# A change to a kernel

A Trainium2 kernel in Tile. Each change is traced through the code before it is run; then its result is given, and at the end why.

## The inputs

From the reference program:

~~~python
D_MODEL = 2048
BATCH = 1
SEQ = 1024
DEPTH = 1
N_MIXERS = 4
MIX_WIDTH = D_MODEL
RMS_EPS = 1e-6
NEG_INF = -1e30
S5_GROUP = 16
S5_GROUPS = MIX_WIDTH // S5_GROUP
S5_STATE = 64
S5_DT_MIN = 1e-3
S5_DT_MAX = 1e-1
DIFF_HEADS = 16
DIFF_HEAD_DIM = MIX_WIDTH // (2 * DIFF_HEADS)
Q_BLOCK = 128
MOBA_HEADS = 16
MOBA_HEAD_DIM = MIX_WIDTH // MOBA_HEADS
MOBA_BLOCK = 256
MOBA_TOPK = 3
MOBA_Q_CHUNK = 16
SWA_Q_HEADS = 32
SWA_KV_HEADS = 4
SWA_HEAD_DIM = MIX_WIDTH // SWA_Q_HEADS
SWA_WINDOW = 128
kernel_name = 'hybrid_s5_diff_moba_swa_trunk'
_drawn_inputs = setup_inputs
def setup_inputs(seed: int = 0) -> dict:
    key = jax.random.key(seed)
    ks = jax.random.split(key, 32)
    f32 = jnp.float32
    d, e = D_MODEL, MIX_WIDTH
    n_a, n_b, n_c, n_d = (_n_layers_of(0), _n_layers_of(1), _n_layers_of(2), _n_layers_of(3))
    g, p, c = S5_GROUPS, S5_STATE, S5_GROUP
    def nrm(k, shape, scale):
        return jax.random.normal(k, shape, f32) * scale
    swa_cols = SWA_Q_HEADS * SWA_HEAD_DIM + 2 * SWA_KV_HEADS * SWA_HEAD_DIM + e
    n_idx = jnp.arange(p, dtype=f32)
    return {
        'x': nrm(ks[0], (BATCH, SEQ, d), 1.0),
        'pre_norm': 1.0 + nrm(ks[1], (DEPTH, d), 0.02),
        'post_norm': 1.0 + nrm(ks[2], (DEPTH, d), 0.02),
        's5_w_in': nrm(ks[3], (n_a, d, 2 * e), d ** -0.5),
        's5_a_re': -0.5 + nrm(ks[4], (n_a, g, p), 0.01),
        's5_a_im': math.pi * n_idx + nrm(ks[5], (n_a, g, p), 0.01),
        's5_log_dt': jax.random.uniform(ks[6], (n_a, g), f32, math.log(S5_DT_MIN), math.log(S5_DT_MAX)),
        's5_b_re': nrm(ks[7], (n_a, g, p, c), (2 * c) ** -0.5),
        's5_b_im': nrm(ks[8], (n_a, g, p, c), (2 * c) ** -0.5),
        's5_c_re': nrm(ks[9], (n_a, g, c, p), 0.5),
        's5_c_im': nrm(ks[10], (n_a, g, c, p), 0.5),
        's5_d': nrm(ks[11], (n_a, e), 1.0),
        's5_w_glu': nrm(ks[12], (n_a, e, e), e ** -0.5),
        's5_b_glu': nrm(ks[13], (n_a, e), 0.01),
        's5_w_out': nrm(ks[14], (n_a, e, d), e ** -0.5),
        'diff_w_in': nrm(ks[15], (n_b, d, 4 * e), d ** -0.5),
        'diff_lq1': nrm(ks[16], (n_b, DIFF_HEAD_DIM), 0.1),
        'diff_lk1': nrm(ks[17], (n_b, DIFF_HEAD_DIM), 0.1),
        'diff_lq2': nrm(ks[18], (n_b, DIFF_HEAD_DIM), 0.1),
        'diff_lk2': nrm(ks[19], (n_b, DIFF_HEAD_DIM), 0.1),
        'diff_subln': 1.0 + nrm(ks[20], (n_b, 2 * DIFF_HEAD_DIM), 0.02),
        'diff_w_out': nrm(ks[21], (n_b, e, d), e ** -0.5),
        'moba_w_in': nrm(ks[22], (n_c, d, 4 * e), d ** -0.5),
        'moba_w_out': nrm(ks[23], (n_c, e, d), e ** -0.5),
        'swa_w_in': nrm(ks[24], (n_d, d, swa_cols), d ** -0.5),
        'swa_sinks': nrm(ks[25], (n_d, SWA_Q_HEADS), 0.5),
        'swa_w_out': nrm(ks[26], (n_d, e, d), e ** -0.5),
    }
def setup_inputs(seed=0):
    import zlib
    import numpy as np
    out = dict(_drawn_inputs(seed))
    spreads = {}
    factors = {'post_norm': 3.904, 's5_a_re': 8.0, 's5_b_glu': 8.0}
    for name, (base, spread) in spreads.items():
        noise = np.random.default_rng([zlib.crc32(name.encode()), seed]).standard_normal(out[name].shape)
        drawn = base * np.exp(spread * noise) if base else spread * noise
        out[name] = jnp.asarray(drawn.astype(out[name].dtype))
    for name, factor in factors.items():
        out[name] = (out[name] * factor).astype(out[name].dtype)
    return out
~~~

## The kernel

This version passes the check below. Parts that the changes do not touch are left out, as marked.

~~~python
import math
from collections import deque
from contextlib import ExitStack
import concourse.bass as bass
import concourse.tile as tile
from concourse import mybir
from concourse._compat import with_exitstack
F32 = mybir.dt.float32
F32R = mybir.dt.float32r
I32 = mybir.dt.int32
AF = mybir.ActivationFunctionType
OP = mybir.AluOpType
AX = mybir.AxisListType
EPS = 1e-6
NS = 8
NK = 128
GC = 16
NP = 64
MAGIC = 1.5 * 2.0 ** 23
# ... lines 20 to 24 left out
def _exp(op, v, pool, out, x, shape):
# ... lines 26 to 31 left out
    op(v.tensor_scalar, n, xc, 1.44269504088896341, MAGIC, op0=OP.mult, op1=OP.add)
    op(v.tensor_scalar, n, n, -MAGIC, None, op0=OP.add)
# ... lines 34 to 45 left out
def _rsqrt(nc, pool, dst, var, tag, n=1, k=1.0, meanwhile=None):
# ... lines 47 to 50 left out
    if meanwhile is not None:
# ... lines 52 to 58 left out
def s5_trunk_kernel(ctx: ExitStack, tc: tile.TileContext, x, pre_norm, post_norm, w_in, a_re, a_im,
# ... lines 60 to 63 left out
    KT = D // 128
    G = D // GC
    HB = G // 4
    E2 = 2 * D
    x, out = x[0], out[0]
    w_in, w_glu, w_out = w_in[0], w_glu[0], w_out[0]
    consts = ctx.enter_context(tc.tile_pool(name="consts", bufs=1))
    actp = ctx.enter_context(tc.tile_pool(name="acts", bufs=4 * KT))
    wp = ctx.enter_context(tc.tile_pool(name="weights", bufs=3))
    ev = ctx.enter_context(tc.tile_pool(name="evac", bufs=3))
    ps = ctx.enter_context(tc.tile_pool(name="psum", bufs=4, space=bass.MemoryType.PSUM))
    dram = ctx.enter_context(tc.tile_pool(name="scratch", bufs=1, space=bass.MemoryType.DRAM))
    ctx.enter_context(tc.manual_schedule())
    def bank(tag):
        return ps.tile([128, 512], F32, tag=tag, name="ps_" + tag)
    assert KT == 16
    KH = KT // 2
    WTERM = {1: (1, 1), 2: (2, 1), 3: (2, 2), 4: "T4", 5: "T1", 6: "T2", 7: "T3"}
    ATERM = {1: "A11", 2: "A12", 3: "S4", 4: "A22", 5: "S1", 6: "S2", 7: "S3"}
    GLU_ORDER = (1, 6, 7, 4, 5, 3, 2)
    OUT_ORDER = (5, 1, 6, 7, 4, 3, 2)
    pieces = []
    units = [(0, (0,)), (1, (0,)), (0, (1,)), (1, (1,))] + [(t, (0, 1)) for t in range(2, 2 * KT)]
    for t, _ in units:
        for k0 in range(0, KT, 4):
            pieces.append(("in", t, k0))
    for kind, order in (("glu", GLU_ORDER), ("out", OUT_ORDER)):
        for m in order:
            for nb in range(2):
                for kt in range(KH):
                    pieces.append((kind, m, (nb, kt)))
    last = len(pieces) - KH
    raw_t, hi_t, lo_t = {}, {}, {}
    late = {}
    def quad(kind, q, kt, c0, cols=512):
        r, c = q
# ... lines 100 to 110 stand in the diff
            nc.sync.dma_start(rf.rearrange("p (k n) -> p k n", k=4), src)
            return
        nb, kt = b
        t = WTERM[a]
        if isinstance(t, tuple):
            nc.sync.dma_start(rf, quad(kind, t, kt, 512 * nb))
        elif (kind, t) in t_d:
            nc.sync.dma_start(rf, t_d[kind, t][kt][:, 512 * nb:512 * nb + 512])
        else:
            nc.sync.dma_start(rf, quad(kind, {"T3": (2, 2), "T4": (2, 1)}[t], kt, 512 * nb))
            o = late["act2"].tile([128, 512], F32, name="act2")
            nc.sync.dma_start(o, quad(kind, (1, 2), kt, 512 * nb) if t == "T3" else
                              t_d[kind, "T2"][kt][:, 512 * nb:512 * nb + 512])
            r.append(o)
    def split_piece(i):
        if i >= len(pieces) or i not in raw_t:
            return
        l, *more = raw_t.pop(i)
        lf = l.bitcast(F32)
# ... lines 130 to 141 stand in the diff
    kio = consts.tile([128, 128], F32)
    cmask = consts.tile([128, GC], F32)
    sgn = consts.tile([128, 1], F32)
    hpi = consts.tile([128, 1], F32)
    nc.gpsimd.iota(kio, pattern=[[1, 128]], base=0, channel_multiplier=-1,
                   allow_small_or_imprecise_dtypes=True)
    v.tensor_scalar(ident, kio, 0.0, None, op0=OP.is_equal)
    nc.gpsimd.iota(kio, pattern=[[1, 128]], base=0, channel_multiplier=0,
                   allow_small_or_imprecise_dtypes=True)
    v.tensor_tensor(cmask, ident[:, 0:16], ident[:, 32:48], op=OP.add)
    v.tensor_tensor(cmask, cmask, ident[:, 64:80], op=OP.add)
# ... lines 153 to 157 left out
    bhalf = consts.tile([128, KT], F32)
    dcol = consts.tile([128, HB], F32)
    tab2 = consts.tile([128, 3, G // 2], F32)
# ... lines 161 to 163 left out
    u_d = [dram.tile([NS, GC, 8, NK], F32, name=f"u_d{t}") for t in range(KT)]
    g_d = [dram.tile([8, GC, NS, NK], F32, name=f"g_d{t}") for t in range(KT)]
    z_d = [dram.tile([2, 128, 512], F32, name=f"z_d{t}") for t in range(KT)]
    t_d = {(kind, t): [dram.tile([128, 1024], F32, name=f"{kind}_{t}_{kt}") for kt in range(KH)]
           for kind, ts in (("glu", ("T1", "T2", "T3", "T4")), ("out", ("T1", "T2"))) for t in ts}
    gs_d = {t: [dram.tile([128, 512], F32, name=f"g_{t}_{kt}") for kt in range(KH)] for t in ("S1", "S2")}
    ys_d = {t: [dram.tile([128, 512], F32, name=f"y_{t}_{kt}") for kt in range(KH)] for t in ATERM.values()}
    NHP = 3
    hp_d = [dram.tile([128, 2, 128], F32, name=f"hp_d{i}") for i in range(NHP)]
    xk = x.rearrange("(k s) d -> s k d", s=NS)
    NQ = KT // 4
    p0 = ExitStack()
    keep = p0.enter_context(tc.tile_pool(name="keep", bufs=1))
    p0s = ExitStack()
    sm = p0s.enter_context(tc.tile_pool(name="small", bufs=1))
# ... lines 179 to 194 left out
    for s in range(4):
        for c in range(NQ):
            t = actp.tile([128, 512], F32, name="act")
            nc.sync.dma_start(t, xk[s][:, c * 512:(c + 1) * 512])
            xa[s, c] = t
    load_piece(0)
    for t, src in ((ldt, log_dt.rearrange("a g -> g a")), (lr, a_re[0]), (li, a_im[0])):
        nc.sync.dma_start(t, src)
    load_piece(1)
    load_piece(2)
    load_piece(3)
    for half in range(2):
        for kt in range(KT):
            hT[kt, half] = (actp.tile([128, 512], F32R, name="act"), actp.tile([128, 512], F32R, name="act"))
    p0x = ExitStack()
    xp = p0x.enter_context(tc.tile_pool(name="xload", bufs=4))
    def load_x(s):
        t = xp.tile([128, D], F32, name="x_t")
        nc.sync.dma_start(t, xk[s])
        for c in range(NQ):
            xa[s, c] = t[:, c * 512:(c + 1) * 512]
    sqa = ev.tile([128, 512], F32, name="ev_t", bufs=2)
# ... lines 217 to 224 left out
    def rstd_x(s0, n):
        c = slice(s0, s0 + n)
        v.tensor_reduce(var[:, c], ssq[:, c], axis=AX.X, op=OP.add)
        v.tensor_scalar(var[:, c], var[:, c], 1.0 / D, EPS, op0=OP.mult, op1=OP.add)
        _rsqrt(nc, sm, rstd[:, c], var[:, c], "xr%d" % n, n)
# ... lines 230 to 232 left out
    def scale_x(s, c):
        if (s + c) % 2 == 0:
            act.activation(xa[s, c], xa[s, c], AF.Copy, scale=rstd[:, s:s + 1])
        else:
            v.tensor_scalar(xa[s, c], xa[s, c], rstd[:, s:s + 1], None, op0=OP.mult)
    def trans_x(half, kt, bk=None, js=(0, 1, 2, 3)):
        if kt >= KT:
            return
        pb = bank("s") if bk is None else bk
        c, o = divmod(kt * 128, 512)
# ... lines 243 to 251 left out
        act.activation(h, pb, AF.Copy, scale=gain[:, kt:kt + 1])
        v.scalar_tensor_tensor(l, pb, gain[:, kt:kt + 1], h.bitcast(F32), op0=OP.mult, op1=OP.subtract)
    ops = deque()
    def chain(lst):
        def op(f, *a, **k):
            lst.append(lambda: f(*a, **k))
# ... lines 258 to 261 left out
    def merge(a, b):
        while a or b:
            for q in (a, b):
                if q:
                    ops.append(q.popleft())
# ... lines 267 to 280 left out
    op(gp.tensor_scalar, n_, th, 2.0 / math.pi, MAGIC, op0=OP.mult, op1=OP.add)
    op(gp.tensor_scalar, n_, n_, -MAGIC, None, op0=OP.add)
# ... lines 283 to 302 left out
    op(gp.tensor_scalar, m_, n_, 0.25, MAGIC, op0=OP.mult, op1=OP.add)
    op(gp.tensor_scalar, m_, m_, -MAGIC, None, op0=OP.add)
# ... lines 305 to 323 left out
    op(gp.tensor_tensor, ta[:, 0], ta[:, 0], tb[:, 0], op=OP.subtract)
# ... lines 325 to 336 left out
    op(gp.tensor_tensor, t3, t3, t4, op=OP.subtract)
# ... lines 338 to 343 left out
    op(gp.tensor_scalar, m_, tau, MAGIC, -MAGIC, op0=OP.add, op1=OP.add)
    op(gp.tensor_tensor, ch[:, 0], am, am, op=OP.mult)
    op(gp.tensor_tensor, tau, tau, m_, op=OP.subtract)
    op(gp.tensor_scalar, ch[:, 1], tau, 96.0, -96.0, op0=OP.add, op1=OP.add)
    op(gp.tensor_tensor, ch[:, 2], tau, ch[:, 1], op=OP.subtract)
# ... lines 349 to 351 left out
    for lo_, n in ((1, 1), (2, 2), (4, 4)):
# ... lines 353 to 358 left out
        op(gp.tensor_tensor, pr[:, so], ta[:, :n], tb[:, :n], op=OP.subtract)
# ... lines 360 to 363 left out
    def params(n):
        for _ in range(n):
            if ops:
                ops.popleft()()
# ... lines 368 to 373 left out
    def vec_rest():
        pb = bank("s")
        pe.transpose(pb[:, :2 * KT], gtmp, ident[:2 * KT, :2 * KT])
        v.tensor_scalar(bhalf, pb[:, KT:2 * KT], 0.5, None, op0=OP.mult)
# ... lines 378 to 381 left out
    def prep():
        while not x_done:
# ... lines 384 to 387 left out
        big = p1.enter_context(tc.tile_pool(name="prep", bufs=1))
# ... lines 389 to 401 left out
        v.tensor_copy(tab2[:NP], pv[:, :, :, 0])
        v.tensor_copy(tab2[NP:], pv[:, :, :, 1])
        yield
        pst = big.tile([128, HB, 2, 4, 9], F32, name="st3")
        for f, p in enumerate((pr, pi)):
            po = pst[:, :, f].rearrange("p h g t -> p t h g")
            for t0 in range(0, 9, 4):
# ... lines 409 to 413 left out
                act.activation(po[:NP, t0:t0 + nt], pv, AF.Copy)
# ... lines 415 to 417 left out
        def transposed(src, st, scale):
            o = st.rearrange("p h g c -> p c h g")
            for c0 in range(0, GC, 4):
# ... lines 421 to 424 left out
                act.activation(o[:, c0:c0 + 4], pv, AF.Copy, scale=scale)
                yield pv, slice(c0, c0 + 4)
        for _ in range(YA):
            yield
        st = big.tile([128, HB, 2, 4, GC], F32, name="st12")
# ... lines 430 to 439 left out
        for c0 in (0, 8):
            sl = slice(c0, c0 + 8)
            for o, a, b, op in ((0, 0, 1, OP.subtract), (1, 1, 0, OP.add)):
                t1 = ev.tile([128, 512], F32, name="ev_t", bufs=2).rearrange("g (c p) -> g c p", c=8)[:G]
# ... lines 444 to 450 left out
        st = big.tile([128, HB, 4, GC], F32, name="st3")
        for _ in range(YB):
            yield
        for _ in transposed(lambda c: bb[:, c].rearrange("g a p -> g (a p)"), st, 1.0):
            yield
        nc.gpsimd.dma_start(tab_d[:, :, 128:192], st.rearrange("p h g c -> p h (g c)"))
        zpad = ev.tile([128, 128], F32, name="ev_t", bufs=2)
# ... lines 458 to 464 left out
    s5 = None
    S_b = []
    def s5_begin():
        nonlocal s5
        s5 = s5s.enter_context(tc.tile_pool(name="s5", bufs=1))
        t = s5.tile([128, 4, NK], F32, name="S")
        v.memset(t, 0.0)
        S_b.append(t)
    def s5_tile():
        return s5.tile([128, 256], F32, name="wsum", bufs=4)
    C0 = math.sqrt(2.0 / math.pi)
    rot = [128, 2, 2, NK]
    def s5_steps(h):
        st = {}
        blk, o = divmod(h, 2)
        def tab():
            st["t"] = s5.tile([128, 264], F32, name="tab", bufs=2)
            nc.sync.dma_start(st["t"], tab_d[:, h])
        def tab_in():
            n = G * 2 * NP
            st["P"] = s5.tile([128, 4, 2, NP], F32, name="pw")
            st["B"] = s5.tile([128, 4, 2, NP], F32, name="bb")
# ... lines 487 to 492 left out
        def out_coef(part):
# ... lines 494 to 500 left out
            if part == 0:
                st["Q"] = s5.tile([128, 4, 9, GC], F32, name="Q", bufs=2)
                v.tensor_tensor(st["Q"], cf(0), fld(0), op=OP.mult)
            elif part == 1:
                st["tmp"] = s5.tile([128, 4, 9, GC], F32, name="otmp", tag="rotV")
                v.tensor_tensor(st["tmp"], cf(1), fld(1), op=OP.mult)
            else:
                v.tensor_tensor(st["Q"], st["Q"], st["tmp"], op=OP.add)
        def in_coef(part):
            P, B = st["P"], st["B"]
            shp = [128, 4, 2, NP]
            if part == 0:
                st["wa"] = s5.tile(shp, F32, name="rotcb")
                v.tensor_tensor(st["wa"], P[:, :, 0:1].to_broadcast(shp), B, op=OP.mult)
            elif part == 1:
                st["wb"] = s5.tile(shp, F32, name="rotsb")
                v.tensor_tensor(st["wb"], P[:, :, 1:2].to_broadcast(shp), B, op=OP.mult)
            else:
                W = st["W1"] = s5.tile([128, 4, 2, NP], F32, name="W1", bufs=2)
# ... lines 520 to 534 stand in the diff
                v.tensor_scalar(m, w, -0.25, -0.25, op0=OP.is_lt, op1=OP.add)
                v.tensor_tensor(m, m, w, op=OP.add)
        def sincos():
            w, m = st["w"], st["m"]
            c = s5.tile([128, 2, NK], F32, name="cos", bufs=2)
            s = s5.tile([128, 2, NK], F32, name="sin", bufs=2)
            act.activation(w, w, AF.Abs)
            act.activation(m, m, AF.Abs)
            act.activation(c, w, AF.Sin, bias=hpi, scale=-2.0 * math.pi)
            act.activation(s, m, AF.Sin, bias=hpi, scale=-2.0 * math.pi)
            st["cb"] = c[:, None].to_broadcast(rot)
            st["sb"] = s[:, None].to_broadcast(rot)
# ... lines 547 to 552 left out
        def evac():
            hs = st["hs"] = s5.tile([128, 128], F32, name="H")
            act.activation(hs[:, GC:], st["Hp"][:, GC:128], AF.Copy)
# ... lines 556 to 558 left out
            t = st["T"] = s5.tile([128, 4, 128], F32, name="T", bufs=2)
# ... lines 560 to 563 left out
        def load_u():
            st["U"] = s5.tile([128, 4, NK], F32, name="U", bufs=2)
# ... lines 566 to 575 left out
        def times(src, which):
            st["A" if which == "cb" else "B"] = s5.tile(rot, F32, name="rot" + which)
            v.tensor_tensor(st["A" if which == "cb" else "B"], st[src], st[which], op=OP.mult)
        def unrot():
            V = st["V"] = s5.tile(rot, F32, name="rotV", tag="rotV")
            v.tensor_tensor(V[:, 0], st["A"][:, 0], st["B"][:, 1], op=OP.add)
            v.tensor_tensor(V[:, 1], st["A"][:, 1], st["B"][:, 0], op=OP.subtract)
        def scan():
            X = st["X"] = s5.tile(rot, F32, name="rotX")
            for i in range(2):
                r8 = tab2[:, 0, 2 * h + i:2 * h + i + 1].to_broadcast([128, NK])
                for hh in range(2):
                    v.tensor_tensor_scan(X[:, hh, i], r8, st["V"][:, hh, i], 0.0, op0=OP.mult, op1=OP.add)
        def state(par):
            S = S_b[0].rearrange("p (i a) k -> p a i k", a=2)
            n = NK - 1
            sl = slice(64 * par, 64 * par + 64)
            A, B = st["A"], st["B"]
            v.tensor_tensor(S[0:64, par, :, 1:], A[sl, 0, :, :n], B[sl, 1, :, :n], op=OP.subtract)
# ... lines 595 to 602 left out
        def gelu(i):
            y = st["y"]
            if i == 0:
                t = st["gt"] = s5.tile([128, 512], F32, name="gel_t")
                act.activation(t, y, AF.Square)
                act.activation(t, t, AF.Copy, scale=C0 * 0.044715, bias=C0)
            elif i == 1:
                v.tensor_tensor(st["gt"], st["gt"], y, op=OP.mult)
            elif i == 2:
                act.activation(st["gt"], st["gt"], AF.Tanh)
            else:
                g = s5.tile([128, 512], F32, name="gel_g")
                v.scalar_tensor_tensor(g, st["gt"], 1.0, y, op0=OP.add, op1=OP.mult)
# ... lines 616 to 622 stand in the diff
                (52, times, ("X", "cb")), (53, times, ("X", "sb")), (54, state, (0,)), (55, state, (1,)),
                (62, output, ()), (65, gelu, (0,)), (67, gelu, (1,)), (68, gelu, (2,)), (70, gelu, (3,))]
    def weight_sums(kind, kt, c, tile_):
        b = {}
        cols = slice(256 * c, 256 * c + 256)
        qs = ((1, 1), (1, 2), (2, 2)) + (((2, 1),) if kind == "glu" else ())
# ... lines 629 to 635 stand in the diff
        def first():
            sub("T1", (1, 2), (1, 1), (1, 1))
            if kind == "glu":
                sub("T3", (2, 2), (1, 2), (1, 2))
        def second():
            sub("T2", (2, 2), (1, 1), (2, 2))
            if kind == "glu":
                sub("T4", (2, 1), (2, 2), (2, 1))
        return load, first, second
    tsets = deque(lambda f, kind=kind, kt=kt, c=c: weight_sums(kind, kt, c, f)
                  for kind in ("glu", "out") for c in range(4) for kt in range(KH))
    TICK, TSET = 26, 17
    thunks = {}
    def at(slot, f, *a):
        thunks.setdefault(slot, []).append((f, a))
    def plan(start):
# ... lines 652 to 656 left out
        while tsets and i + 10 < start + TICK * HB + 60:
            load, first, second = tsets.popleft()(s5_tile)
            at(i, load)
# ... lines 660 to 662 left out
    slot = [0]
    bg = [prep()]
    def advance(n):
        for _ in range(n):
            if bg[0] is not None and slot[0] >= BG0:
                if next(bg[0], 0) == 0:
                    bg[0] = None
                    plan(slot[0] + 14)
            for f, a in thunks.pop(slot[0], []):
                f(*a)
            slot[0] += 1
    def flush():
        while bg[0] is not None or thunks:
# ... lines 676 to 687 stand in the diff
        return g_d[KH * (kh - 1) + kt].rearrange("g c s k -> (g c) (s k)")[:, 512 * (h - 1):512 * h]
    S = {}
    def pair(pool):
        name = "act2" if pool is not actp else "act"
        return pool.tile([128, 512], F32R, name=name), pool.tile([128, 512], F32R, name=name)
    def split(h, l, r=None):
        r = l.bitcast(F32) if r is None else r
        act.activation(h, r, AF.Copy)
        v.tensor_tensor(l, r, h.bitcast(F32), op=OP.subtract)
    first_of_g = deque()
    def first_g():
        if first_of_g:
            kt, h, l = first_of_g.popleft()
            split(h, l)
            S["glu", 1][kt] = h, l
    pending = deque()
    evw = {}
    def evac_unit(t, h, p, i):
        if t < KT:
            o = ev.tile([128, 4, NK], F32, name="ev")
            act.activation(o[:, ::-1], p.rearrange("p (s k) -> p s k", s=4), AF.Copy)
            for j in range(4):
                nc.sync.dma_start(u_d[t][4 * (1 - h) + j].rearrange("c g k -> g c k"), o[:, j])
        elif i == 0:
            w = evw[h] = ev.tile([128, 512], F32, name="ev_t", bufs=2)
            act.activation(w, p, AF.Tanh, scale=0.5)
# ... lines 714 to 727 left out
    for s in (2, 3):
# ... lines 729 to 732 left out
        if s == 3:
            split_piece(0)
        for k in range(NE):
            trans_x(0, k, first[k], (s,))
    split_piece(1)
    hooks = {}
    def hook(ui, kt, f, *a):
        hooks.setdefault((ui, kt), []).append((f, a))
# ... lines 741 to 752 left out
    for ui, (t, halves) in enumerate(units):
        pp = {h: bank("d") for h in halves} if ui else pp0
        lastz = ui == len(units) - 1
        for k0 in range(0, KT, 4):
            i = PI[0]
            wh, wl = begin_piece()
            for s in xload.get(i, ()):
                load_x(s)
            for j in range(4):
                kt = k0 + j
                js = slice(j * 128, (j + 1) * 128)
                tg = [(pp[h], hT[kt, h][0], hT[kt, h][1]) for h in halves]
# ... lines 765 to 774 left out
                for f, a in hooks.get((ui, kt), ()):
                    f(*a)
                if ui == 2 and kt == KT - 1:
                    x_done.append(1)
                advance(len(halves))
                for _ in range(len(halves)):
                    if pending and pending[0][0] <= slot[0]:
                        evac_unit(*pending.popleft()[1])
                if lastz and kt % 2 == 1:
                    first_g()
        for i in range(1 if t < KT else 2):
            for h in pp:
                pending.append((slot[0] + 4 + 2 * i, (t, h, pp[h], i)))
        if KT < 16 or lastz:
            while pending:
                evac_unit(*pending.popleft()[1])
        if ui == len(units) - 2:
            flush()
# ... lines 793 to 798 stand in the diff
                nc.sync.dma_start(l.bitcast(F32), g_src((1, 1), kt))
# ... lines 800 to 813 stand in the diff
            if i < n:
                got[i] = load(i)
# ... lines 816 to 822 stand in the diff
        t = pool.tile([128, 512], F32, name="act" if pool is actp else "act2")
        nc.sync.dma_start(t, src)
        return t
    def fetch_a(kind, m):
        term = ATERM[m]
        S[kind, m] = {}
        quads = {"A11": (1, 1), "A12": (1, 2), "A21": (2, 1), "A22": (2, 2)}
        def get(kt):
            h, l = pair(actp)
            raw = []
            if kind == "out":
                nc.sync.dma_start(l.bitcast(F32), ys_d[term][kt])
            elif term == "S2":
                raw = [fetch(g_src(q, kt), actp) for q in ((2, 1), (2, 2), (1, 1))]
            elif term == "S3":
                raw = [fetch(g_src(q, kt), actp) for q in ((1, 1), (2, 1))]
            elif term == "S4":
                raw = [fetch(g_src((1, 2), kt), act2), fetch(gs_d["S2"][kt], act2)]
            else:
                nc.sync.dma_start(l.bitcast(F32), gs_d["S1"][kt] if term == "S1" else g_src(quads[term], kt))
            return h, l, raw
        def use(kt, t):
            h, l, raw = t
            if len(raw) == 3:
                a, b, c = raw
                v.tensor_tensor(b, a, b, op=OP.add)
                store(gs_d["S1"][kt], b)
                v.tensor_tensor(c, b, c, op=OP.subtract)
                store(gs_d["S2"][kt], c)
                raw = [c]
            elif raw:
                a, b = raw
                v.tensor_tensor(a, a, b, op=OP.subtract)
# ... lines 856 to 862 stand in the diff
        v.tensor_tensor(o, p, a[k], op=OP.add)
        d[k] = o
    def first_product(k, p):
        X[k] = actp.tile([128, 512], F32, name="act")
        act.activation(X[k], p, AF.Copy)
    def gate_tile(h, n, q):
        st = {}
        k = n % KH
        def load():
            st["z"] = fin.tile([128, 512], F32, name="zl", bufs=2)
            nc.sync.dma_start(st["z"], z_d[n][h - 1])
            st["g"] = fin.tile([128, 512], F32, name="gl", bufs=2)
            nc.sync.dma_start(st["g"], g_src((h, 1 + n // KH), k))
        def tanh():
            act.activation(q[k], q[k], AF.Tanh, scale=0.25, bias=bhalf[:, n:n + 1])
        def mix():
            t = q[k]
            v.scalar_tensor_tensor(t, t, 1.0, st["z"], op0=OP.add, op1=OP.mult)
            v.tensor_tensor(t, t, st["g"], op=OP.mult)
        def sums():
            if (h, n // KH) == (2, 0):
                store(ys_d["A22"][k], K1[k])
            elif (h, n // KH) == (2, 1):
                v.tensor_tensor(K1[k], U3[k], K1[k], op=OP.add)
                store(ys_d["S1"][k], K1[k])
                K2[k] = U3.pop(k)
            elif (h, n // KH) == (1, 1):
                t = U2.pop(k)
                store(ys_d["A11"][k], t)
                v.tensor_tensor(K1[k], K1[k], t, op=OP.subtract)
                store(ys_d["S2"][k], K1[k])
                r = K2.pop(k)
                v.tensor_tensor(r, t, r, op=OP.subtract)
                store(ys_d["S3"][k], r)
            else:
                t, r = X.pop(k), K1.pop(k)
                store(ys_d["A12"][k], t)
                v.tensor_tensor(r, t, r, op=OP.subtract)
                store(ys_d["S4"][k], r)
        return load, tanh, mix, sums
    def gate_tiles(h, ns, q):
        tiles = [gate_tile(h, n, q) for n in ns]
        mid.append(tiles[0][0])
# ... lines 906 to 912 stand in the diff
            if m == 1:
                front.append(lambda k=k, p=p: first_product(k, p))
# ... lines 915 to 921 stand in the diff
    kinds = [("glu", m) for m in GLU_ORDER] + [("out", m) for m in OUT_ORDER]
    Y = {}
    ysum = [fin.tile([128, 4, 4], F32, name=f"ysum{h}") for h in range(2)]
    yr = [fin.tile([128, 4], F32, name=f"yr{h}") for h in range(2)]
    pgain = []
    gained = deque()
    def y_tile(h, s, n):
        Y[h, s, n] = actp.tile([128, 512], F32, name="act")
        return Y[h, s, n]
    def final(h, s, n):
# ... lines 932 to 937 stand in the diff
            v.tensor_tensor(Y[h, s, n], Y[h, s, n], pgain[n], op=OP.mult)
    def late_sums(s, lo, hi):
        v.tensor_tensor(Y[0, s, hi], Y[0, s, hi], Y[1, s, hi], op=OP.add)
        v.tensor_tensor(Y[1, s, hi], Y[1, s, lo], Y[1, s, hi], op=OP.add)
        final(1, s, hi)
    def out_evac(m, nb, s, p):
        lo, hi = nb, 2 + nb
        if m == 5:
            act.activation(y_tile(1, s, hi), p, AF.Copy)
        elif m == 1:
            act.activation(y_tile(0, s, lo), p, AF.Copy)
        elif m == 6:
# ... lines 950 to 956 stand in the diff
        elif m == 3:
            v.tensor_tensor(Y[0, s, hi], p, Y[0, s, hi], op=OP.add)
            final(0, s, hi)
        else:
            v.tensor_tensor(Y[0, s, lo], p, Y[0, s, lo], op=OP.add)
            final(0, s, lo)
    def out_scale(h):
        yv = fin.tile([128, 4], F32, name="yv")
        v.tensor_reduce(yv, ysum[h], axis=AX.X, op=OP.add)
        v.tensor_scalar(yv, yv, 1.0 / (64.0 * D), EPS, op0=OP.mult, op1=OP.add)
        _rsqrt(nc, fin, yr[h], yv, "yr", 4, 0.125)
    def out_x(h, s, n):
        xr = act2.tile([128, 512], F32, name="act2")
        nc.gpsimd.dma_start(xr, xk[4 * h + s][:, n * 512:(n + 1) * 512])
        return xr
    def out_add(h, s, n, xr):
        v.scalar_tensor_tensor(Y[h, s, n], Y[h, s, n], yr[h][:, s:s + 1], xr, op0=OP.mult, op1=OP.add)
    def out_store(h, s, n, q):
        q.dma_start(ok[4 * h + s][:, n * 512:(n + 1) * 512], Y[h, s, n])
    def load_gain():
        for n in range(4):
            g = act2.tile([128, 512], F32, name="act2")
            nc.gpsimd.dma_start(g, bass.AP(tensor=post_norm.tensor, offset=post_norm.offset + 512 * n,
                                           ap=[[0, 128], [1, 512]]))
            pgain.append(g)
    def second_half(i, xr):
        s, n = divmod(i, 4)
        while any(g[0] == 1 and g[1] == s for g in gained):
            gain_next()
        out_add(1, s, n, xr)
        if i > 0:
            out_store(1, *divmod(i - 1, 4), nc.gpsimd)
    xs = {}
    side.extend([lambda: None] * 20)
# ... lines 991 to 996 stand in the diff
        if (kind, m) == ("out", 5):
            load_gain()
# ... lines 999 to 1005 stand in the diff
            if (kind, m, nb) == ("out", 2, 1):
                break
            for kt in range(KH):
                wh, wl = begin_piece()
                ah, al = S[kind, m][kt]
# ... lines 1011 to 1017 stand in the diff
                        terms = ((wh[:, js], ah), (wh[:, js], al), (wl[:, js], ah))
                    else:
# ... lines 1020 to 1056 stand in the diff
        y1 = fin.tile([128, 1], F32, name="yq", bufs=2)
        v.tensor_tensor(yv, ysum[0][:, s, 0:1], ysum[0][:, s, 2:3], op=OP.add)
        v.tensor_tensor(yv, yv, ysum[0][:, s, 3:4], op=OP.add)
        v.tensor_scalar(yv, yv, 1.0 / (64.0 * D), EPS, op0=OP.mult, op1=OP.add)
        Ys = Y[0, s, 1]
        v.tensor_tensor(Ys, pp[s], Ys, op=OP.add)
        j = ev.tile([128, 512], F32, name="ev_t", bufs=2)
        act.activation(j, Ys, AF.Square, accum_out=y1)
        v.scalar_tensor_tensor(yv, y1, 1.0 / (64.0 * D), yv, op0=OP.mult, op1=OP.add)
        _rsqrt(nc, fin, yr[0][:, s:s + 1], yv, "yl", 1, 0.125,
               lambda: v.tensor_tensor(Ys, Ys, pgain[1], op=OP.mult))
# ... lines 1068 to 1074 stand in the diff
def kernel(**inputs):
    import numpy as np
    import concourse.bacc as bacc
    from concourse.bass_utils import run_bass_kernel_spmd
    nc = bacc.Bacc("TRN2", target_bir_lowering=False, num_devices=1)
    arrays, args = {}, []
    for name in _INS:
        a = np.ascontiguousarray(inputs[name])
        arrays[f"in_{name}_dram"] = a
        args.append(nc.dram_tensor(f"in_{name}_dram", a.shape, mybir.dt.from_np(a.dtype), kind="ExternalInput").ap())
    shape = tuple(inputs['x'].shape)
    args.append(nc.dram_tensor("out_0_dram", shape, F32, kind="ExternalOutput").ap())
# ... lines 1087 to 1090 left out
~~~

## The check

Each version is built for the chip and then run in the instruction-level simulator with its race detector on. The run must end, and the outputs must be finite and agree with the reference within bounds. A version can fail by a data race, a semaphore race, a deadlock, NaN or inf, wrong values, a read of memory that it has not written, or a refusal by the build. The simulator fills memory that was never written with NaN and refuses most reads of bytes that still belong to an earlier tile. Tile gives a tile its slot at its first write; tiles of one tag take their slots in the order in which the code first writes them, while other ready work may be reordered; a deadlock over slots is found when the kernel is built.

## Change 1, to the kernel above

~~~diff
--- before.py
+++ after.py
@@ -100,11 +100,19 @@
         r0 = (1024 * (r - 1) if kind == "glu" else 1024 * (2 - r)) + 128 * kt
         c0 += 1024 * (c - 1)
         return (w_glu if kind == "glu" else w_out)[r0:r0 + 128, c0:c0 + cols]
+    wn = {"w_raw": 0, "w_hi": 0}
+    def w_tile(name):
+        wn[name] += 1
+        pool, bufs = wp, {"w_raw": 7, "w_hi": 3}[name]
+        if "wp2" in late:
+            if wn[name] % {"w_raw": 9, "w_hi": 4}[name] >= bufs:
+                pool, bufs = late["wp2"], {"w_raw": 2, "w_hi": 1}[name]
+        return pool.tile([128, 512], F32R, name=name, bufs=bufs)
     def load_piece(i, ahead=False):
         if i >= len(pieces) or i >= last and not ahead:
             return
         kind, a, b = pieces[i]
-        r = raw_t[i] = [wp.tile([128, 512], F32R, name="w_raw", bufs=7)]
+        r = raw_t[i] = [w_tile("w_raw")]
         rf = r[0].bitcast(F32)
         if kind == "in":
             src = w_in[b * 128:(b + 4) * 128, a * 128:(a + 1) * 128].rearrange("(k p) n -> p k n", p=128)
@@ -130,12 +138,12 @@
         if more:
             v.tensor_tensor(more[0], lf, more[0], op=OP.subtract)
             lf = more[0]
-        h = (wp if i < last else actp).tile([128, 512], F32R, name="w_hi" if i < last else "act")
+        h = w_tile("w_hi") if i < last else actp.tile([128, 512], F32R, name="act")
         act.activation(h, lf, AF.Copy)
         if i >= last:
             l = actp.tile([128, 512], F32R, name="act")
         elif pieces[i][0] == "in" or (pieces[i][0], WTERM[pieces[i][1]]) not in t_d:
-            l = wp.tile([128, 512], F32R, name="w_raw", bufs=7)
+            l = w_tile("w_raw")
         v.tensor_tensor(l, lf, h.bitcast(F32), op=OP.subtract)
         hi_t[i], lo_t[i] = h, l
     ident = consts.tile([128, 128], F32)
@@ -520,15 +528,18 @@
                 v.tensor_tensor(W[:, :, 0], st["wa"][:, :, 0], st["wb"][:, :, 1], op=OP.subtract)
                 v.tensor_tensor(W[:, :, 1], st["wa"][:, :, 1], st["wb"][:, :, 0], op=OP.add)
         def phase(i):
-            if i == 0:
+            if i < 0:
                 st["w"] = s5.tile([128, 2, NK], F32, name="ph_w")
-                st["m"] = s5.tile([128, 2, NK], F32, name="ph_m")
+                m = st["m"] = s5.tile([128, 2, NK], F32, name="ph_m")
+                for j in range(2):
+                    q = 2 * h + j
+                    act.activation(m[:, j], kio, AF.Copy, scale=tab2[:, 1, q:q + 1], bias=MAGIC)
+                    act.activation(m[:, j], m[:, j], AF.Copy, bias=-MAGIC)
+                return
             w, m = st["w"], st["m"]
             if i < 2:
                 q = 2 * h + i
                 f1 = tab2[:, 1, q:q + 1]
-                v.tensor_scalar(m[:, i], kio, f1, MAGIC, op0=OP.mult, op1=OP.add)
-                v.tensor_scalar(m[:, i], m[:, i], -MAGIC, None, op0=OP.add)
                 v.scalar_tensor_tensor(w[:, i], kio, f1, m[:, i], op0=OP.mult, op1=OP.subtract)
                 v.scalar_tensor_tensor(w[:, i], kio, tab2[:, 2, q:q + 1], w[:, i], op0=OP.mult, op1=OP.add)
             else:
@@ -616,7 +627,7 @@
                 for j in range(4):
                     nc.gpsimd.dma_start(g_d[blk][4 * o + j].rearrange("c s k -> s c k"), g[:, NK * j:NK * j + NK])
         return [(0, tab, ()), (1, tab_in, ()), (8, in_coef, (0,)), (9, in_coef, (1,)), (10, in_coef, (2,)),
-                (12, phase, (0,)), (13, phase, (1,)), (14, phase, (2,)),
+                (10, phase, (-1,)), (12, phase, (0,)), (13, phase, (1,)), (14, phase, (2,)),
                 (15, out_coef, (0,)), (16, out_coef, (1,)), (17, out_coef, (2,)), (18, sincos, ()),
                 (22, build, ()), (26, evac, ()), (34, load_u, ()), (44, chunk_in, ()),
                 (48, times, ("pv", "cb")), (49, times, ("pv", "sb")), (50, unrot, ()), (51, scan, ()),
@@ -629,7 +640,7 @@
         def load():
             for q in qs:
                 b[q] = tile_()
-                nc.sync.dma_start(b[q], quad(kind, q, kt, 256 * c, 256))
+                nc.gpsimd.dma_start(b[q], quad(kind, q, kt, 256 * c, 256))
         def sub(t, x, y, into):
             v.tensor_tensor(b[into], b[x], b[y], op=OP.subtract)
             nc.gpsimd.dma_start(t_d[kind, t][kt][:, cols], b[into])
@@ -676,12 +687,18 @@
             advance(1)
     BG0, YA, YB = KT, 6, 7
     PI = [0]
-    LA, SA = 4, 2
+    LA, SA = [4], [2]
+    loaded, done = [3], [1]
     def begin_piece():
         i = PI[0]
         PI[0] += 1
-        load_piece(i + LA)
-        split_piece(i + SA)
+        for _ in range(2):
+            if loaded[0] < i + LA[0]:
+                loaded[0] += 1
+                load_piece(loaded[0])
+            if done[0] < i + SA[0]:
+                done[0] += 1
+                split_piece(done[0])
         return hi_t.pop(i), lo_t.pop(i)
     def g_src(q, kt):
         h, kh = q
@@ -793,6 +810,7 @@
             s5s.close()
             fin = ctx.enter_context(tc.tile_pool(name="fin", bufs=1))
             act2 = late["act2"] = ctx.enter_context(tc.tile_pool(name="act2", bufs=KT))
+            late["wp2"] = ctx.enter_context(tc.tile_pool(name="wp2", bufs=1))
             S["glu", 1] = {}
             for kt in range(KH):
                 h, l = pair(act2)
@@ -800,14 +818,18 @@
                 first_of_g.append((kt, h, l))
     ok = out.rearrange("(k s) d -> s k d", s=NS)
     front, mid, back, side = deque(), deque(), deque(), deque()
-    def step():
-        for _ in range(2):
-            if front:
-                front.popleft()()
-        for q in (back, mid, mid, side):
-            if q:
-                q.popleft()()
-    def ahead(n, load, use, lag=2, queue=None):
+    BUDGET = 3
+    def step(used=0):
+        def take(q):
+            nonlocal used
+            f = q.popleft()
+            used += f[0] if isinstance(f, tuple) else 0
+            (f[1] if isinstance(f, tuple) else f)()
+        for q, n in ((front, 8), (back, 1), (mid, 4), (side, 1)):
+            while q and n and (used + (q[0][0] if isinstance(q[0], tuple) else 0) <= BUDGET or q is back):
+                take(q)
+                n -= 1
+    def ahead(n, load, use, lag=2, queue=None, cost=1):
         queue = back if queue is None else queue
         got = {}
         def item(i):
@@ -816,7 +838,7 @@
             if i >= lag:
                 use(i - lag, got.pop(i - lag))
         for i in range(n + lag):
-            queue.append(lambda i=i: item(i))
+            queue.append((cost if i >= lag else 0, lambda i=i: item(i)))
     def store(dst, t):
         nc.gpsimd.dma_start(dst, t)
     def fetch(src, pool):
@@ -856,7 +878,7 @@
                 raw = [a]
             split(h, l, *raw)
             S[kind, m][kt] = h, l
-        ahead(KH, get, use)
+        ahead(KH, get, use, cost={("glu", "S2"): 3, ("glu", "S3"): 2, ("glu", "S4"): 2}.get((kind, term), 1))
     X, U2, U3, K1, K2 = {}, {}, {}, {}, {}
     def add_to(d, k, p, a):
         o = a[k] if d is a else actp.tile([128, 512], F32, name="act")
@@ -906,7 +928,7 @@
         for i, t in enumerate(tiles):
             if i + 1 < len(tiles):
                 mid.append(tiles[i + 1][0])
-            mid.extend(t[1:])
+            mid.extend(((0, t[1]), (2, t[2]), ({(2, 0): 0, (2, 1): 1, (1, 1): 2, (1, 0): 1}[h, ns[0] // KH], t[3])))
     def glu_evac(m, nb, pp):
         ks = range(4 * nb, 4 * nb + 4)
         for k, p in zip(ks, pp):
@@ -915,7 +937,7 @@
                 continue
             for d, a in {6: ((U2, X),), 7: ((U3, U2),), 4: ((K1, U3),), 5: ((U3, U3), (U2, U2)), 3: ((U2, U2),),
                          2: ((X, X),)}[m]:
-                front.append(lambda k=k, p=p, d=d, a=a: add_to(d, k, p, a))
+                front.append((1, lambda k=k, p=p, d=d, a=a: add_to(d, k, p, a)))
         if m in (4, 5, 3, 2):
             h, nh, q = {4: (2, 0, K1), 5: (2, 1, U3), 3: (1, 1, U2), 2: (1, 0, X)}[m]
             gate_tiles(h, [KH * nh + k for k in ks], q)
@@ -932,6 +954,7 @@
         j = ev.tile([128, 512], F32, name="ev_t", bufs=2)
         act.activation(j, Y[h, s, n], AF.Square, accum_out=ysum[h][:, s, n:n + 1])
         gained.append((h, s, n))
+        side.append((1, gain_next))
     def gain_next():
         if gained:
             h, s, n = gained.popleft()
@@ -950,7 +973,7 @@
             v.tensor_tensor(y_tile(0, s, hi), p, Y[0, s, lo], op=OP.add)
         elif m == 7:
             v.tensor_tensor(y_tile(1, s, lo), p, Y[0, s, hi], op=OP.add)
-            mid.append(lambda: late_sums(s, lo, hi))
+            mid.append((2, lambda: late_sums(s, lo, hi)))
         elif m == 4:
             v.tensor_tensor(Y[1, s, lo], p, Y[1, s, lo], op=OP.add)
             final(1, s, lo)
@@ -991,6 +1014,7 @@
     while tsets:
         side.extend(tsets.popleft()(lambda: act2.tile([128, 512], F32, name="act2")[:, :256]))
         side.extend([lambda: None] * 2)
+    LA[0], SA[0] = 5, 3
     for q, (kind, m) in enumerate(kinds):
         if q + 1 < len(kinds):
             fetch_a(*kinds[q + 1])
@@ -999,7 +1023,7 @@
         if (kind, m) == ("out", 3):
             side.extend([lambda: None] * 6)
             side.append(lambda: out_scale(1))
-            ahead(16, lambda i: out_x(1, *divmod(i, 4)), second_half, lag=4, queue=side)
+            ahead(16, lambda i: out_x(1, *divmod(i, 4)), second_half, lag=4, queue=side, cost=1)
             side.append(lambda: out_store(1, 3, 3, nc.gpsimd))
         for nb in range(2):
             pp = [bank("ds"[nb]) for _ in range(4)]
@@ -1011,7 +1035,7 @@
                 start, stop = kt == 0, kt == KH - 1
                 if (kind, m) == ("out", 2):
                     load_piece(last + kt, True)
-                    split_piece(last + kt - 2)
+                    split_piece(last + kt - 3)
                 for j in range(4):
                     js = slice(j * 128, (j + 1) * 128)
                     if kind == "glu":
@@ -1020,37 +1044,33 @@
                         terms = ((ah[:, js], wh), (ah[:, js], wl), (al[:, js], wh))
                     for i, (st_, mv) in enumerate(terms):
                         pe.matmul(pp[j], lhsT=st_, rhs=mv, start=start and i == 0, stop=stop and i == 2)
-                step()
-                if kind == "out":
-                    gain_next()
-                if (kind, m) == ("out", 2):
-                    for j in range(12 * kt // KH, 12 * (kt + 1) // KH):
-                        xs[divmod(j, 4)] = out_x(0, *divmod(j, 4))
+                step(1 + ((kind, m) in (("out", 7), ("out", 4))) + (1 if (kind, m) == ("out", 2) else 0))
+                if (kind, m) == ("out", 2) and kt >= 4:
+                    xs[0, kt - 4] = out_x(0, 0, kt - 4)
             if kind == "glu":
                 glu_evac(m, nb, pp)
             else:
                 for s in range(4):
-                    front.append(lambda m=m, nb=nb, s=s, p=pp[s]: out_evac(m, nb, s, p))
+                    front.append((int(m not in (5, 1)), lambda m=m, nb=nb, s=s, p=pp[s]: out_evac(m, nb, s, p)))
     ws = []
     for s in range(4):
         ss = slice(s * 128, (s + 1) * 128)
-        if s == 1:
+        if s < 3:
             for n in range(4):
-                xs[3, n] = out_x(0, 3, n)
+                xs[s + 1, n] = out_x(0, s + 1, n)
         for kt in range(KH):
             if s == 0:
-                split_piece(last + kt + min(2, KH - 1 - kt))
+                for j in range(kt, min(kt + 4, KH)):
+                    split_piece(last + j)
                 ws.append((hi_t.pop(last + kt), lo_t.pop(last + kt)))
             wh, wl = ws[kt]
             ah, al = S["out", 2][kt]
             pe.matmul(pp[s], lhsT=ah[:, ss], rhs=wh, start=kt == 0, stop=False)
             pe.matmul(pp[s], lhsT=ah[:, ss], rhs=wl, start=False, stop=False)
             pe.matmul(pp[s], lhsT=al[:, ss], rhs=wh, start=False, stop=kt == KH - 1)
-            step()
-            gain_next()
-        if s == 0:
-            while front:
-                front.popleft()()
+            step(2)
+        while front:
+            front.popleft()[1]()
         while any(g[0] == 0 and g[1] == s for g in gained):
             gain_next()
         yv = fin.tile([128, 1], F32, name="yp", bufs=2)
@@ -1068,7 +1088,7 @@
         for n in (0, 2, 3, 1):
             out_add(0, s, n, xs[s, n])
             out_store(0, s, n, act)
-    while back or side:
+    while back or mid or side:
         step()
 _INS = ['x', 'pre_norm', 'post_norm', 's5_w_in', 's5_a_re', 's5_a_im', 's5_log_dt', 's5_b_re', 's5_b_im',
         's5_c_re', 's5_c_im', 's5_d', 's5_w_glu', 's5_b_glu', 's5_w_out']
~~~

### Trace

1. Hunks in order.
 - `w_tile` counts allocations and sends some `w_raw` and `w_hi` tiles to `wp2` once it exists. `load_piece` and `split_piece` use it.
 - `phase(-1)` moves the MAGIC rounding to the Scalar engine at slot 10.
 - The `weight_sums` loads move from sync to gpsimd.
 - `begin_piece` gets counters `loaded` and `done`, with `LA`, `SA` going from 4, 2 to 5, 3 before the glu phase.
 - `wp2` is opened beside `act2`: 3 tiles of 2048 B.
 - `step` becomes a budget of 3 with costs. `ahead`, the gate items, `add_to`, `gain_next`, `late_sums`, `out_evac` and `second_half` carry costs.
 - In ("out", 2) the extra split is `last + kt - 3`. `out_x` loads are spread out, and the tail drains differently.

2. Does `begin_piece` keep the old order? At i=0, `loaded` 3 < 4 loads piece 4 and `done` 1 < 2 splits piece 2, as before. At the first glu piece one extra load and one extra split follow. `hi_t` then holds i..i+3, four tiles, against 3 slots in `wp` and 1 in `wp2`. The modulus 4 alternates them, and the last "in" unit's four pieces already follow that pattern. Closed.

3. `w_raw`: 9 slots. In a tuple phase each piece allocates a raw and a lo. Outside ("out", 2), with its extra loads and splits, a lo allocated at begin i is free by begin i+4, eight allocations later, inside the distance of 9. A T piece whose raw is also its lo is followed by 5 raws and at most 3 los before it frees. Closed.

4. ("out", 2), kt=0: `split_piece(last - 3)` finds piece last-3 already loaded (last-8+5), so it splits early, giving a fifth live hi. Its slot waits for the matmuls of last-8. Those need only hi and lo tiles already split, so PE does not depend on the waiting ACT instruction. At kt=1 and kt=2 the slots wait on last-6 and last-5, also already split. No cycle.

5. Space in bytes: acts 64·2048=131072, weights 20480, evac 10240, act2 32768, wp2 6144, fin zl/gl 8192; sum 208896. The SBUF page of the Trainium skill gives about 208 KiB usable. That leaves about 3,900 for the printed consts (ident 512, kio 512, tab2 768, dcol 128, bhalf 64, cmask 64 and a few words) and the small fin tiles, under 3 KiB in all. Some consts lines are left out, so this total is not complete.

6. `phase(-1)`: Copy with a [128,1] scale and an immediate bias. The Trainium skill's ScalarE page gives one fused multiply-add, so adding MAGIC still rounds to an integer. `tab2` is written in `prep`, before `plan`. `ph_m` is last read by `sincos` at slot 18, and the next head writes it at 26+10. Legal and ordered. The gpsimd loads of weight sums read only kernel inputs.

7. Does the new budget keep `mid` in time for its consumers? `ys_d["S1"][k]` is stored by `sums` of (2, 1), queued by glu m=5. It is read by `nc.sync.dma_start(l.bitcast(F32), ys_d[term][kt])` when `fetch_a("out", 5)` runs at the start of glu m=2. Nothing but `step` advances `mid`. Each m has 16 steps, and each glu step starts with `used=1`. A mix costs 2, so it runs only when `used` is at most 1. `back` always pops, one item per step for 10 steps: costs 0, 0, then c eight times.

8. glu m=4. After nb=0, `mid` holds the gates of k=0..3. Steps 9 and 10: two front adds and a back item of cost 1 give used 4, so `mid` is blocked. Steps 11 to 14 run one mix each (`sums` costs 0), and the four tiles finish. The nb=1 gates are then queued.

9. glu m=5, back = S4 at cost 2.
 - Steps 1 and 2: front brings used to 3. L0, L1 and tanh0 pass at step 1; the mix does not.
 - Steps 3 to 8: 1+2=3, and a mix would need 5.
 - Steps 9 to 12: eight front adds (`U3` and `U2` for four k), two a step, used 3 or more.
 - Steps 13 to 16: the four mixes of m=4's nb=1 run. At step 16 the first two loads of m=5's gates also run.
 No S1 store has been made.

10. glu m=3, back = A12 at cost 1.
 - Steps 1 to 4: front adds of m=5 nb=1, used at least 3; only tanh0 passes.
 - Steps 5 to 8: 1+1=2, and 2+2=4 > 3; steps 9 and 10: two front adds and a back item of cost 1 give used 4; so the mix is blocked.
 - Steps 11 to 16: mix at 11, `sums` (cost 1) at 12. The next mix cannot share that step, as 2+2=4. So three tiles finish: S1 k=0, 1, 2 are stored at 12, 14, 16.

11. glu m=2. `back` item 0 loads S1[0], item 1 loads S1[1], item 2 loads S1[2], all stored. Item 3, at step 4, loads `ys_d["S1"][3]`. Was mix3 run by then? Steps 1 and 2: two front adds of m=3 nb=1 each, used 3. Steps 3 and 4: back use cost 1 gives used 2, and the mix is refused. The mix stays refused to step 10. Items 4 to 7 load S1[4..7], whose gates stand behind k=3 in the queue. Thus five tiles of S1 are read by code traced before the store that fills them.

12. Can the dependency tracker repair this? It orders by the sequence in which the code issues accesses. The later `store(ys_d["S1"][k], ...)` becomes a write after the read. The old `step` took two `mid` items on every step regardless of cost, which kept the stores earlier. Here no line drains `mid` before `fetch_a`; the final `while back or mid or side` is far too late.

13. Could a slot cycle come first? Lagging gates keep up to 32 `act` tiles alive beside 32 of S, exactly 64. In ("out", 5) nb=1, the four `y_tile` writes and the `h` write at step 9 together need slots of pairs freed by matmuls of steps 9 and 10, whose weights are already split, so that one moves on. Out 1 is tighter but also closes by a hand count. A builder deadlock remains possible, not shown.

14. Weighing: weights, space and phase hold as far as printed. The certain fault is the starved `mid` queue: the fetch of S1[3] reads DRAM scratch never written, on every schedule. The forecast is a refused or NaN-filled read of unwritten memory, with a slot deadlock as the lesser alternative.

Verdict before the run: it reads memory that it has not written, or goes out of bounds (chance of passing: 5 in 100).

### Result

The version deadlocked.

~~~text
DeadlockException: Deadlock detected!
Tile act_13708 (needed by I-13763, InstActivation from kernel.py::712) is waiting for a slot of tag 'act' (without tag= or offset=, a tile's tag is its name) of pool 'acts' (bufs=64); all of that tag's slots are held by act_10717, act_10738, act_10740, act_10909, act_10911, act_10951, act_10953, act_12322, act_12324, act_12326, act_12328, act_12508, act_12510, act_12512, act_12514, act_12712, act_12714, act_12716, act_12718, act_12904, act_12906, act_12908, act_12910, act_13100, act_13102, act_13123, act_13125, act_13306, act_13308, act_13309, act_13332, act_13334, act_13335, act_13358, act_13 [cut]
If the tiles on a line above must be live at the same time, raise bufs= for their tag or give some of them another tag.
  line 1107, in kernel: with tile.TileContext(nc) as tc:
~~~

## Trying a fix

Steps 9 to 11 and 13 found it: starved `mid` keeps product tiles alive, so `act_13708`, written by `split`'s activation (I-13763, line 712), likely finds all 64 `acts` slots held; the list is cut. `mid` needs its old two items; zero-cost `side` items must not be refused either.

~~~diff
--- before.py
+++ after.py
@@ -827,5 +827,8 @@
             (f[1] if isinstance(f, tuple) else f)()
         for q, n in ((front, 8), (back, 1), (mid, 4), (side, 1)):
-            while q and n and (used + (q[0][0] if isinstance(q[0], tuple) else 0) <= BUDGET or q is back):
+            while q and n:
+                c = q[0][0] if isinstance(q[0], tuple) else 0
+                if c and used + c > BUDGET and not (q is back or q is mid and n > 2):
+                    break
                 take(q)
                 n -= 1
~~~

Sixteen gate items per half now end within eight steps, so products free their slots and `ys_d` is stored before `fetch_a`. `late_sums`, which cost 2 after `step(2)` always refused, now precedes m=4. Weight sums regain one item a step. Glu phases still reach exactly 64 `act` tiles, and the tail reaches 16 `act2` tiles with one more waiting on an add. Left-out lines and the early split of `last - 3` keep some risk. Chance of passing: 76 in 100.

The patched version passed the check.

The pass shows that the floor of two `mid` items a step and the zero-cost rule together cure the fault; the patched version was not run on a chip. It gives up `BUDGET` as a cap on `mid`: that queue too may now take a step above 3, as `back` already could. The zero-cost rule for `side` was not tested alone, so "must not be refused" is unproven. "Now precedes m=4" is loose: the `late_sums` of nb=1 run in out 4's steps 1 to 4, before its evacuations.

## Why change 1 failed

The rule is the message's: a tile waits until a slot of its tag is released, and here the releases of the `K1` and `X` tiles stand in `mid`, which the budget may refuse. Before the change, `for q in (back, mid, mid, side)` popped two `mid` items on every step whatever they cost, which matches the sixteen gate items of a half to its eight steps.

On a chip. The build stops while the instructions are being ordered, so no program exists and nothing reaches a chip.

The trace in hindsight. Step 13 stopped too early: it ends at "Out 1 is tighter but also closes by a hand count", with no count shown, and the growing `Y` set is not carried on to out 4. Carrying the rates of steps 7 to 10 on through out 6 leaves seven `K1` and seven `X` tiles live. At step 3 of out 4, likely, these 14, 31 `Y` tiles, 16 of `S["out", 4]` and three `l` tiles fill all 64 slots, and the first `h` needs one more.

Steps 7 to 11 reached the true mechanism, and their count of S1 stores holds on recount: S1[3] is fetched at step 4 of glu 2 and stored at step 12. Step 14 ranked that read first, though Tile finds a slot deadlock while building, before any read runs. In the patched version that read is cured too: the gates of m=5 end by step 8 of glu 3, before `fetch_a("out", 5)` runs at the start of glu 2.

To carry over. When a fixed drain rate becomes a cost budget, carry the backlog into every later phase and add its live tiles to that phase's own against `bufs`. Where a version has both a slot deadlock and a bad read, the build reports the deadlock first.
